# A change to a kernel

A Trainium2 kernel in Tile for eight cores. Each change is traced through the code before it is run; then its result is given, and at the end why.

## The inputs

From the reference program:

~~~python
D_MODEL = 1024
BATCH = 1
SEQ = 512
DEPTH = 2
HEAD_DIM = 64
BLOCK = 128
A_GROUPS = ((128, 1), (512, 4), (2048, 16))
A_HEADS = 8
A_TOTAL_HEADS = len(A_GROUPS) * A_HEADS
B_Q_HEADS = 8
B_KV_HEADS = 2
B_WINDOW = 128
C_HEADS = 8
C_Q_RANK = 256
C_KV_RANK = 128
C_NOPE = 64
C_ROPE = 32
C_V = 64
ROPE_BASE = 10000.0
REL_BUCKETS = 32
REL_MAX_DIST = 2048
N_REL_HEADS = A_TOTAL_HEADS + B_Q_HEADS
N_BRANCH = 3
BRANCH_WIDTH = 512
D_FF = 2816
CONV_WIDTH = 3
ALPHA = (2 * DEPTH) ** 0.25
BETA = (8 * DEPTH) ** -0.25
LN_EPS = 1e-5
RMS_EPS = 1e-6
NEG = -1e30
A_QKV_COLS = len(A_GROUPS) * 3 * A_HEADS * HEAD_DIM
B_Q_COLS = B_Q_HEADS * HEAD_DIM
B_KV_COLS = 2 * B_KV_HEADS * HEAD_DIM
C_DQ_COLS = C_Q_RANK
C_DKV_COLS = C_KV_RANK + C_ROPE
GATE_COLS = N_BRANCH * D_MODEL
D_IN = IN_SPLITS[-1] + GATE_COLS
kernel_name = "hybrid_dilated_swa_mla_convglu_block"
_drawn_inputs = setup_float32
def setup_float32(seed: int = 0) -> dict:
    key = jax.random.key(0)
    ks = jax.random.split(key, 20)
    f32 = jnp.float32
    nrm = lambda k, shape, scale: jax.random.normal(k, shape, f32) * scale
    return {
        'x': jax.random.normal(ks[0], (BATCH, SEQ, D_MODEL), f32),
        'rel_table': nrm(ks[1], (REL_BUCKETS, N_REL_HEADS), 0.2),
        'w_in': nrm(ks[2], (DEPTH, D_MODEL, D_IN), D_MODEL ** -0.5),
        'b_gate': nrm(ks[3], (DEPTH, GATE_COLS), 0.01),
        'sinks': nrm(ks[4], (DEPTH, B_Q_HEADS), 0.5),
        'q_norm_g': 1.0 + nrm(ks[5], (DEPTH, C_Q_RANK), 0.05),
        'kv_norm_g': 1.0 + nrm(ks[6], (DEPTH, C_KV_RANK), 0.05),
        'w_uq': nrm(ks[7], (DEPTH, C_Q_RANK, C_HEADS * (C_NOPE + C_ROPE)), C_Q_RANK ** -0.5),
        'w_ukv': nrm(ks[8], (DEPTH, C_KV_RANK, C_HEADS * (C_NOPE + C_V)), C_KV_RANK ** -0.5),
        'w_branch': nrm(ks[9], (DEPTH, N_BRANCH, BRANCH_WIDTH, D_MODEL), BRANCH_WIDTH ** -0.5 * BETA),
        'w_out': nrm(ks[10], (DEPTH, D_MODEL, D_MODEL), D_MODEL ** -0.5 * BETA),
        'ln1_g': 1.0 + nrm(ks[11], (DEPTH, D_MODEL), 0.05),
        'ln1_b': nrm(ks[12], (DEPTH, D_MODEL), 0.01),
        'w_ffn_up': nrm(ks[13], (DEPTH, D_MODEL, 2 * D_FF), D_MODEL ** -0.5),
        'conv_w': nrm(ks[14], (DEPTH, CONV_WIDTH, 2 * D_FF), CONV_WIDTH ** -0.5),
        'conv_b': nrm(ks[15], (DEPTH, 2 * D_FF), 0.01),
        'w_ffn_down': nrm(ks[16], (DEPTH, D_FF, D_MODEL), D_FF ** -0.5 * BETA),
        'ln2_g': 1.0 + nrm(ks[17], (DEPTH, D_MODEL), 0.05),
        'ln2_b': nrm(ks[18], (DEPTH, D_MODEL), 0.01),
    }
def setup_float32(seed=0):
    import zlib
    import numpy as np
    out = dict(_drawn_inputs(seed))
    spreads = {}
    factors = {'rel_table': 8.0,
     'b_gate': 8.0,
     'sinks': 8.0,
     'q_norm_g': 8.0,
     'kv_norm_g': 8.0,
     'w_uq': 2.96,
     'ln1_b': 3.887,
     'conv_b': 8.0,
     'ln2_b': 4.029}
    for name, (base, spread) in spreads.items():
        noise = np.random.default_rng([zlib.crc32(name.encode()), seed]).standard_normal(out[name].shape)
        drawn = base * np.exp(spread * noise) if base else spread * noise
        out[name] = __import__('jax').numpy.asarray(drawn.astype(out[name].dtype))
    for name, factor in factors.items():
        out[name] = (out[name] * factor).astype(out[name].dtype)
    return out
def setup_inputs():
    return {k: jnp.asarray(v).astype(jnp.bfloat16) for k, v in setup_float32(0).items()}
~~~

## The kernel

This version passes the check below. Parts that the changes do not touch are left out, as marked.

~~~python
import math
import ml_dtypes
import numpy as np
import concourse.bass as bass
from concourse import mybir
BF = mybir.dt.bfloat16
F32 = mybir.dt.float32
HF = mybir.dt.float16
A = mybir.AluOpType
AF = mybir.ActivationFunctionType
AX = mybir.AxisListType.X
G = [list(range(8))]
NEG = -1e30
ALPHA = 4.0 ** 0.25
# ... lines 15 to 18 left out
def _dbg(name, ap):
    pass
# ... lines 21 to 39 left out
def kernel(tc, ins, outs):
    nc = tc.nc
    bf = ml_dtypes.bfloat16
    pid = nc.partition_id()
    sync, vec, act, pool, pe = nc.sync, nc.vector, nc.scalar, nc.gpsimd, nc.tensor
# ... lines 45 to 52 left out
    L = oh_np.shape[1]
    causal_T = np.where(p[None, :] >= p[:, None], 0.0, NEG).astype(np.float32)
    causal_Q = causal_T.T.copy()
    cst_np = np.concatenate([ident_np, np.ones((128, 128), np.float32), perm_np.reshape(128, 512), causal_T, causal_Q,
# ... lines 57 to 65 left out
    rope_q = np.concatenate([np.ones((64, 512), np.float32), np.concatenate([cos, cos], 1).T, np.concatenate([-sin, sin], 1).T], 0)
    rope_q_d = nc.inline_tensor(np.ascontiguousarray(rope_q), name="cst_rq")
    mask4_np = (p[:, None] % 4 == np.arange(4)[None, :]).astype(np.float32) / 16
    mask4_d = nc.inline_tensor(mask4_np, name="cst_m4")
    scratch = nc.dram_tensor("toep", [128, L], BF)
    with tc.sbuf_pool(name="cst", bufs=1) as cp, tc.sbuf_pool(name="wgt", bufs=1) as wp, \
            tc.sbuf_pool(name="sb", bufs=1) as sb, tc.psum_pool(name="ps", bufs=1) as pp:
# ... lines 73 to 78 stand in the diff
        cst = cp.tile([128, cst_np.shape[1]], BF, name="cst")
        sync.dma_start(out=cst[:, 0:256], in_=cst_d[:, 0:256])
        ident = cst[:, 0:128]
        ones = cst[:, 128:256]
        perm = cst[:, 256:768].rearrange("p (b i) -> p b i", b=4)
        cauT = cst[:, 768:896]
        cauQ = cst[:, 896:1024]
        negt = cst[:, 1024:1152]
# ... lines 87 to 93 stand in the diff
        def ld(**kw):
            d = sync.dma_start(**kw)
            if turn[0] is not None:
                after(d, turn[0])
        def load_c(l):
            t = wp.tile([128, 8, 416], BF, name="w_c")
            src = ins["w_in"][l, :, 5376:5792].rearrange("(k p) n -> p k n", p=128)
            for h in range(2):
                ld(out=t[:, 4 * h:4 * h + 4, :], in_=src[:, 4 * h:4 * h + 4, :])
            return t
        def load_in(l):
            src = ins["w_in"][l].rearrange("(k p) n -> p k n", p=128)
            a = lambda g, w: g * 1536 + w * 512 + pid * 64
            bq = 4608 + pid * 64
            bk = 5120 + (pid // 4) * 64
            bv = 5248 + (pid // 4) * 64
# ... lines 110 to 117 left out
        def load_gate(l):
            src = ins["w_in"][l].rearrange("(k p) n -> p k n", p=128)
# ... lines 120 to 125 left out
        def load_cu(l):
            wuq = wp.tile([128, 2, 128], BF, name="w_uq")
            ld(out=wuq[:, :, 0:96], in_=ins["w_uq"][l].rearrange("(k p) n -> p k n", p=128)[:, :, bass.ds(pid * 96, 96)])
            wukv = wp.tile([128, 128], BF, name="w_ukv")
            ld(out=wukv[:], in_=ins["w_ukv"][l][:, bass.ds(pid * 128, 128)])
            return wuq, wukv
        def load_br(l):
            wb = wp.tile([128, 3, 8, 128], BF, name="w_br")
            src = ins["w_branch"][l].rearrange("b (h d) n -> d b h n", d=64)
# ... lines 135 to 137 left out
            wo = wp.tile([128, 8, 128], BF, name="w_o")
            ld(out=wo[:], in_=ins["w_out"][l].rearrange("(k p) n -> p k n", p=128)[:, :, bass.ds(pid * 128, 128)])
            return wb, wo
        def load_ff(l):
            wu = wp.tile([128, 8, 704], BF, name="w_u")
            src = ins["w_ffn_up"][l].rearrange("(k p) n -> p k n", p=128)
            for h in range(2):
                ld(out=wu[:, :, 352 * h:352 * h + 352], in_=src[:, :, bass.ds(pid * 352 + 2816 * h, 352)])
            wd = wp.tile([128, 3, 1024], BF, name="w_d")
# ... lines 147 to 155 left out
        ropek = cp.tile([64, 64], F32, name="ropek")
# ... lines 157 to 161 left out
        w_c = load_c(0)
        sync.dma_start(out=cst[:, 256:1280], in_=cst_d[:, 256:1280])
        w_t = load_in(0)
# ... lines 165 to 173 left out
        nhalf = cp.tile([128, 4], F32, name="nhalf")
# ... lines 175 to 178 left out
        w_g = load_gate(0)
# ... lines 180 to 186 left out
        for l in range(2):
            for h in range(2):
                off = pid * 352 + 2816 * h
# ... lines 190 to 194 left out
        xT = sb.tile([128, 8, 512], HF, name="xT", tag="xT")
# ... lines 196 to 204 left out
        xres = sb.tile([128, 512], F32, name="xres", tag="xres")
        pool.tensor_copy(xres[:], xT[:, bass.ds(pid, 1), :].rearrange("p o t -> p (o t)"))
        rtb = cp.tile([33, 4, 128], BF, name="rtb")
        vec.tensor_copy(rtb[:], rt[:].unsqueeze(2).to_broadcast([33, 4, 128]))
        tv = cp.tile([128, L], BF, name="tv")
        for g in range(4):
            o0, o1 = int(oh_off[g]), int(oh_off[g + 1])
            ps = psum("ps_tv", "g")
# ... lines 213 to 217 left out
        for g in range(4):
            t = cp.tile([128, widths[g]], BF, name=f"bT{g}")
            src = bass.AP(scratch[:, :].tensor, int(oh_off[g]) + 127, [[L - 1, 128], [1, widths[g]]])
            pool.dma_start(out=t[:], in_=src)
            bT.append(t)
        pm = cp.tile([128, 70], F32, name="pm")
# ... lines 224 to 234 stand in the diff
            vec.tensor_copy(pmc[:], ps[:, 0:48])
            vec.tensor_scalar(pmch[:], ps[:, 0:48], 0.5, None, op0=A.mult)
        col = lambda i: pm[:, i:i + 1]
        bQ = []
        def build_bq():
            for g in range(4):
                wide = widths[g] == 256
                t = cp.tile([128, 512 if wide else 128], BF, name=f"bQ{g}")
                ps = psum("ps_bq", "g")
                pe.matmul(ps[:, 0:128], lhsT=bT[g][:, 0:128], rhs=ident, start=True, stop=True)
                if wide:
                    pe.matmul(ps[:, 128:256], lhsT=bT[g][:, 128:256], rhs=ident, start=True, stop=True)
# ... lines 247 to 253 left out
        v0b = cp.tile([128, 4, 2, 65], HF, name="v0b")
        v12 = cp.tile([128, 4, 2, 65], HF, name="v12")
        vC = cp.tile([128, 4, 65], HF, name="vC")
        vec.memset(v0b[:], 1.0)
        vec.memset(v12[:], 1.0)
# ... lines 259 to 274 stand in the diff
            pool.tensor_copy(wuq[:, :, 96:112], wuq[:, :, 80:96])
            pool.tensor_copy(wuq[:, :, 112:128], wuq[:, :, 64:80])
            with tc.collective(replica_groups=G, shared_outs=[ev_c[:]] + [o[:] for o in oev], sems=4, stream="att") as cc:
                s_c, s_o = cc.sems[0], cc.sems[1:]
# ... lines 279 to 306 stand in the diff
                act.copy(chl[:, 0, :], cn[:])
                vec.tensor_tensor(chl[:, 1, :], cn[:], chl[:, 0, :], op=A.subtract)
                ps = psum("ps_ct", "o")
                for j in range(8):
                    pe.matmul(ps[:, 64 * j:64 * j + 64], lhsT=chl[:, j // 4, 128 * (j % 4):128 * (j % 4) + 128], rhs=ident[0:64, 0:64],
                              start=(j == 0), stop=(j == 7), skip_group_check=True)
                vec.tensor_copy(csend[:].rearrange("p a b -> p (a b)"), ps[:])
                inc = cc.remote_dma_broadcast_einops(ev_c[:], csend[:], remote_sem=s_c, repeat="R p a b -> S p a R b")
                cc.wait_inc(s_c, inc, acquire=[ev_c[:]])
                _dbg(f"csend{l}", csend)
                qk = []
                for j in range(4):
# ... lines 319 to 328 stand in the diff
                    qk.append(t)
                q01, k01, q2b, k2b = qk
                xr = xT[:].rearrange("p k (i r) -> p k r i", r=4)
                ps = psum("ps_v", "g")
# ... lines 333 to 346 stand in the diff
                mod4 = lambda t, lo: t[lo:lo + 64, :].rearrange("p (i r) -> p r i", r=4)
                def s_band(q, k, lo, bq, name):
                    out = []
                    for hb in range(2):
                        ps = psum(name)
                        bias = bq[:] if hb == 0 else bq[:, 256:512].unsqueeze(1).to_broadcast([128, 2, 256])
                        pe.matmul(ps[:], lhsT=ident, rhs=bias, start=True, stop=False, skip_group_check=True)
                        for u in range(2):
                            qb = 2 * hb + u
                            lt = q[lo:lo + 64, 128 * qb:128 * qb + 128]
                            if qb == 0:
                                pe.matmul(ps[:, 128:256], lhsT=lt, rhs=k[lo:lo + 64, 0:128], start=False, stop=True, skip_group_check=True)
                            else:
                                pe.matmul(ps[:, 256 * u:256 * u + 256], lhsT=lt, rhs=k[lo:lo + 64, 128 * qb - 128:128 * qb + 128],
                                          start=False, stop=True, skip_group_check=True)
# ... lines 362 to 404 left out
                rq = sb.tile([128, 512], F32, name="rq")
# ... lines 406 to 454 left out
                def shift_a(o, kb, w):
                    o = o.rearrange("p (i r) -> p r i", r=4)
                    for r in range(4):
                        pe.matmul(o[:, r, :], lhsT=stat_bc(nA, r), rhs=id16[:, 32 * kb:32 * kb + w // 4], start=False, stop=True, skip_group_check=True)
                def shift_b(o, kb, w):
                    for u in range(w // 128):
                        pe.matmul(o[:, 128 * u:128 * u + 128], lhsT=stat_bc(mBb, kb + u), rhs=id16, start=False, stop=True, skip_group_check=True)
                if l:
                    nxt(first_p)
                p1 = p_dil(q01, k01, 64, bT[1], nA, "pt1")
                p2 = p_dil(q2b, k2b, 0, bT[2], nA, "pt2")
                p0 = p_band(q01, k01, 0, bT[0], shift_a, "pt0")
                pB = p_band(q2b, k2b, 64, bT[3], shift_b, "ptB")
                th = []
# ... lines 469 to 478 stand in the diff
                    if extra is not None:
                        vec.tensor_tensor(rl[:], po[:, :, 64], extra[:], op=A.add)
                        vec.reciprocal(rl[:], rl[:])
                    else:
                        vec.reciprocal(rl[:], po[:, :, 64])
                    on = sb.tile([128, 4, 64], HF, name=f"on{b}")
                    vec.tensor_tensor(on[:], po[:, :, 0:64], bcast(rl[:], 64), op=A.mult)
                    pt = psum("ps_ot")
                    if mod:
                        for r in range(4):
                            for h in range(2):
                                pe.matmul(pt[64 * h:64 * h + 64, 0:256].rearrange("p (i r) -> p r i", r=4)[:, r, :], lhsT=on[:, r, :],
                                          rhs=ident[:, 64 * h:64 * h + 64], start=(r == 0), stop=True, skip_group_check=True)
                    else:
                        for tb in range(4):
                            h, c = tb // 2, 128 * (tb % 2)
                            pe.matmul(pt[64 * h:64 * h + 64, c:c + 128], lhsT=on[:, tb, :], rhs=ident, start=(tb % 2 == 0), stop=True, skip_group_check=True)
                    vec.tensor_copy(osend[b][:], pt[:, 0:256])
                    inc = cc.remote_dma_broadcast_einops(oev[b][:], osend[b][:], remote_sem=s_o[b], repeat="R p f -> S p R f")
                    cc.wait_inc(s_o[b], inc, acquire=[oev[b][:]])
# ... lines 499 to 521 left out
                for qbs in ((3,), (0, 2), (1,)):
                    ps = psum("ps_sc")
                    off = 0
# ... lines 525 to 529 left out
                    off = 0
# ... lines 531 to 537 left out
                for kbs in ((0,), (1, 3), (2,)):
                    ps = psum("ps_pc")
                    t = sb.tile([128, 512], HF, name=f"pC{kbs[0]}")
                    off = 0
                    for i, kb in enumerate(kbs):
                        n = 512 - 128 * kb
                        for i2, (kk, qq) in enumerate(((kC, qC), (kCl, qC), (kC, qCl))):
                            pe.matmul(ps[:, off:off + n], lhsT=kk[:, 128 * kb:128 * kb + 128], rhs=qq[:, 128 * kb:512],
                                      start=(i == 0 and i2 == 0), stop=False, skip_group_check=True)
                        pe.matmul(ps[:, off:off + 128], lhsT=ident, rhs=cauT, start=False, stop=False, skip_group_check=True)
                        for qb in range(kb, 4):
                            c = off + 128 * (qb - kb)
                            pe.matmul(ps[:, c:c + 128], lhsT=stat_bc(nC, qb), rhs=id16, start=False, stop=True, skip_group_check=True)
                        pC[kb] = t[:, off:off + n]
                        off += n
                    act.activation(t[:, 0:off], ps[:, 0:off], AF.Exp, scale=C_SCALE)
                ps = psum("ps_o", "o")
                po = ps[:, 0:260].rearrange("p (b e) -> p b e", b=4)
                for qb in range(4):
                    for kb in range(qb + 1):
# ... lines 558 to 563 stand in the diff
                for R in range(8):
                    for h in range(2):
                        pe.matmul(pss[h][:, 0:256], lhsT=wb[64 * h:64 * h + 64, b, R, :], rhs=oev[b][64 * h:64 * h + 64, R, :],
                                  start=(R == 0), stop=(R == 7))
                t = sb.tile([128, 512], HF, name=f"prod{b}")
                for h in range(2):
                    vec.scalar_tensor_tensor(t[:, 256 * h:256 * h + 256], th[b][:, 256 * h:256 * h + 256], 1.0, pss[h][:, 0:256], op0=A.add, op1=A.mult)
# ... lines 571 to 577 stand in the diff
                    sl = slice(256 * h, 256 * h + 256)
                    vec.tensor_tensor(ms[:, sl], pr_[2][:, sl], pr_[1][:, sl], op=A.add)
# ... lines 580 to 638 stand in the diff
                    sl = slice(256 * h, 256 * h + 256)
                    for m in range(8):
                        ps = psum("ps_d")
                        for j in range(3):
                            pe.matmul(ps[:, 0:256], lhsT=wd[0:ms_[j], j, 128 * m:128 * m + 128], rhs=hT[j][0:ms_[j], sl], start=(j == 0), stop=(j == 2))
                        if m % 2:
                            vec.tensor_copy(P[h][:, m, :], ps[:, 0:256])
                        else:
# ... lines 647 to 727 stand in the diff
            if W1:
# ... lines 729 to 752 stand in the diff
~~~

## The check

Each version is built for the chip and then run in the instruction-level simulator with its race detector on. The run must end, and the outputs must be finite and agree with the reference within bounds. A version can fail by a data race, a semaphore race, a deadlock, NaN or inf, wrong values, a read of memory that it has not written, or a refusal by the build. The simulator fills memory that was never written with NaN and refuses most reads of bytes that still belong to an earlier tile. Tile gives a tile its slot at its first write; tiles of one tag take their slots in the order in which the code first writes them, while other ready work may be reordered; a deadlock over slots is found when the kernel is built.

## Change 1, to the kernel above

~~~diff
--- before.py
+++ after.py
@@ -73,6 +73,8 @@
         BUFS = {"a": 5, "o": 1, "g": 2}
         def psum(name, tag="a"):
             return pp.tile([128, 512], F32, name=name, tag=tag, bufs=BUFS[tag])
+        def bcast(ap2, n):
+            return ap2.unsqueeze(2).to_broadcast([ap2.shape[0], ap2.shape[1], n])
         def after(dma, ins):
             tc.add_manual_dep(dma.ins, ins.ins.name,
                               mybir.DependencyInfo(mybir.DependencyClass.Sync, mybir.DependencyReason.DATA), reason="load turn")
@@ -87,7 +89,7 @@
         id16 = cst[:, 1152:1280]
         inv_n = cp.tile([128, 1], BF, name="inv_n")[:]
         vec.memset(inv_n, 1.0 / 1024.0)
-        xnat = sb.tile([128, 4, 1024], BF, name="xnat", tag="P")
+        xnat = sb.tile([128, 4, 1024], BF, name="xnat", tag="ev")
         for tb in range(4):
             sync.dma_start(out=xnat[:, tb, :], in_=ins["x"][0, 128 * tb:128 * tb + 128, :])
         turn = [None]
@@ -224,11 +226,38 @@
         pmc = cp.tile([128, 48], F32, name="pmc")
         pmh = cp.tile([128, 6], F32, name="pmh")
         pmch = cp.tile([128, 48], F32, name="pmch")
+        pmb = cp.tile([128, 64], BF, name="pmb")
+        vgb = cp.tile([128, 2, 16, 2], BF, name="vgb")
+        dgc, dgL = {}, {}
+        gbrow = cp.tile([2, 1024], BF, name="gbrow")
+        sync.dma_start(out=gbrow[0:1, :], in_=ins["ln2_g"][1].unsqueeze(0))
+        sync.dma_start(out=gbrow[1:2, :], in_=ins["ln2_b"][1].unsqueeze(0))
+        def diag(eng, l, hf):
+            if l not in dgc:
+                dgc[l] = cp.tile([128, 2, 9, 128], HF, name="dgc")
+            c0 = 12 * (2 * l + hf)
+            eng.tensor_tensor(dgc[l][:, hf, :, :], ident.unsqueeze(1).to_broadcast([128, 9, 128]),
+                              bcast((pmch if hf else pmc)[:, c0:c0 + 9], 128), op=A.mult)
+        def scale_w(eng, dst, src, gi, k0, k1):
+            n = src.shape[2]
+            eng.tensor_tensor(dst[:, k0:k1, :], src[:, k0:k1, :], bcast(pmb[:, gi + k0:gi + k1], n), op=A.mult)
+        def corr_rows(dst, l, which, parts):
+            ps = psum("ps_cr", "g")
+            off = 0
+            for w, c0, c1 in parts:
+                for k in range(8):
+                    pe.matmul(ps[0:2, off:off + c1 - c0], lhsT=vgb[:, which, 8 * l + k, :], rhs=w[:, k, c0:c1],
+                              start=(k == 0), stop=(k == 7), skip_group_check=True)
+                off += c1 - c0
+            act.copy(dst, ps[0:2, 0:off])
         def params_a():
             ps = psum("ps_pm", "g")
             pe.matmul(ps[:, 0:70], lhsT=prA[:], rhs=ident[0:70, 0:70], start=True, stop=True)
             vec.tensor_copy(pm[:], ps[:, 0:70])
             vec.tensor_scalar(pmh[:], ps[:, 64:70], 0.5, None, op0=A.mult)
+            vec.tensor_copy(pmb[:], ps[:, 0:64])
+            vec.tensor_copy(vgb[:, :, :, 0], pmb[:].rearrange("p (w s k) -> p w s k", w=2, s=2)[:, :, 0, :])
+            vec.tensor_copy(vgb[:, :, :, 1], pmb[:].rearrange("p (w s k) -> p w s k", w=2, s=2)[:, :, 1, :])
         def params_b():
             ps = psum("ps_pm", "g")
             pe.matmul(ps[:, 0:48], lhsT=prB[:], rhs=ident[0:48, 0:48], start=True, stop=True)
@@ -259,16 +288,18 @@
         vec.memset(vC[:], 1.0)
         cn = cp.tile([64, 512], F32, name="cn")
         vec.memset(cn[:], 0.0)
-        def bcast(ap2, n):
-            return ap2.unsqueeze(2).to_broadcast([ap2.shape[0], ap2.shape[1], n])
         def stat_bc(m, j):
             return m[:, j:j + 1].to_broadcast([128, 128])
-        def layer(l, xT, xres, W, nxt):
+        def layer(l, X, W, nxt):
             if l:
-                w_c, w_t, w_g, (wuq, wukv), (wb, wo) = (W[k_] for k_ in ("c", "t", "g", "cu", "br"))
+                w_c, w_t, w_g = W["cS"], W["tS"], W["gS"]
+                (wuq, wukv), (wb, wo) = W["cu"], W["br"]
+                xT, xres, rB, rst, msr = X["y"], X["xr"], X["rB"], X["rst"], X["msr"]
+                crow = W["crow"]
             else:
                 w_c, w_t, w_g, (wuq, wukv), (wb, wo), (wu, wd) = W
-            ev_c = sb.tile([128, 8, 8, 64], HF, name="ev_c")
+                xT, xres = X
+            ev_c = sb.tile([128, 8, 8, 64], HF, name="ev_c", tag="ev")
             oev = [sb.tile([128, 8, 256], HF, name=f"oev{b}") for b in range(3)]
             osend = [sb.tile([128, 256], HF, name=f"osend{b}") for b in range(3)]
             csend = sb.tile([128, 8, 64], HF, name="csend")
@@ -279,28 +310,59 @@
                 xo = sb.tile([128, 8, 64], HF, name="xo")
                 pc = psum("ps_c", "o")
                 pst_ = [psum("ps_t") for _ in range(4)] if l else [None] * 4
-                def mm_t(j, k):
-                    pe.matmul(pst_[j][:], lhsT=w_t[j][:, k, :], rhs=xT[:, k, :], start=(k == 0), stop=(k == 7))
-                for k in range(8):
-                    (pool if l else vec).tensor_copy(xo[:, k, :], xT[:, k, bass.ds(pid * 64, 64)])
-                    pe.matmul(pc[0:64, 0:416], lhsT=xo[:, k, :], rhs=w_c[:, k, :], start=(k == 0), stop=(k == 7))
-                    if l:
+                if l:
+                    for h in range(2):
+                        if h:
+                            vec.tensor_copy(xo[:], xT[:, :, bass.ds(pid * 64, 64)])
+                            own = sb.tile([2, 64], HF, name="own")
+                            vec.tensor_copy(own[:], msr[:, bass.ds(pid * 64, 64)])
+                            rown = sb.tile([1, 64], HF, name="rown")
+                            vec.tensor_copy(rown[:], rB[0:1, bass.ds(pid * 64, 64)])
+                            for k in range(8):
+                                pe.matmul(pc[0:64, 0:416], lhsT=xo[:, k, :], rhs=w_c[:, k, :], start=(k == 0), stop=False, skip_group_check=True)
+                            pe.matmul(pc[0:64, 0:416], lhsT=own[:], rhs=crow[:, 0:416], start=False, stop=True, skip_group_check=True)
+                            prm = psum("ps_rm", "g")
+                            for r in range(4):
+                                pe.matmul(prm[:, r:r + 1], lhsT=rB[0:1, :].rearrange("p (i r) -> p r i", r=4)[:, r, :], rhs=ones[0:1, 0:1],
+                                          start=(r == 0), stop=True, skip_group_check=True)
+                            pe.matmul(prm[0:64, 4:5], lhsT=rown[:], rhs=ones[0:1, 0:1], start=False, stop=True, skip_group_check=True)
+                            rm = sb.tile([128, 4], F32, name="rm")
+                            rc = sb.tile([64, 2], F32, name="rc")
+                            vec.tensor_copy(rc[:, 0:1], prm[0:64, 4:5])
+                            vec.tensor_copy(rm[:], prm[:, 0:4])
+                            vec.tensor_tensor(rc[:, 1:2], rc[:, 0:1], rc[:, 0:1], op=A.mult)
+                            rk = sb.tile([64, 64], F32, name="rk")
+                            vec.tensor_scalar(rk[:], ropek[:], rc[:, 0:1], None, op0=A.mult)
                         for j in range(4):
-                            mm_t(j, k)
+                            for k in range(8):
+                                pe.matmul(pst_[j][:, 256 * h:256 * h + 256], lhsT=w_t[j][:, k, :], rhs=xT[:, k, 256 * h:256 * h + 256],
+                                          start=(k == 0 and h == 0), stop=False, skip_group_check=True)
+                    for j in range(4):
+                        pe.matmul(pst_[j][:], lhsT=crow[:, 416 + 128 * j:544 + 128 * j], rhs=msr[:], start=False, stop=True, skip_group_check=True)
+                else:
+                    rk = ropek
+                    for k in range(8):
+                        vec.tensor_copy(xo[:, k, :], xT[:, k, bass.ds(pid * 64, 64)])
+                        pe.matmul(pc[0:64, 0:416], lhsT=xo[:, k, :], rhs=w_c[:, k, :], start=(k == 0), stop=(k == 7))
                 ps = pc
                 ss = sb.tile([64, 2], F32, name="c_ss")
                 junk = sb.tile([64, 256], BF, name="c_junk")
                 act.activation(junk[:], ps[0:64, 0:256], AF.Square, scale=1.0 / 16.0, accum_out=ss[:, 0:1])
                 act.activation(junk[:, 0:128], ps[0:64, 256:384], AF.Square, scale=128.0 ** -0.5, accum_out=ss[:, 1:2])
                 rs = sb.tile([64, 2], F32, name="c_rs")
-                vec.tensor_scalar(ss[:], ss[:], 1e-6, None, op0=A.add)
+                if l:
+                    vec.tensor_scalar(ss[:], ss[:], rc[:, 1:2], 1e-6, op0=A.mult, op1=A.add)
+                else:
+                    vec.tensor_scalar(ss[:], ss[:], 1e-6, None, op0=A.add)
                 pool.tensor_tensor(rs[:], ss[:], nhalf[0:64, 0:2], op=A.pow)
+                if l:
+                    vec.tensor_scalar(rs[:], rs[:], rc[:, 0:1], None, op0=A.mult)
                 vec.scalar_tensor_tensor(cn[:, 0:256], ps[0:64, 0:256], rs[:, 0:1], gqk[:, l, 0:256], op0=A.mult, op1=A.mult)
                 vec.scalar_tensor_tensor(cn[:, 256:384], ps[0:64, 256:384], rs[:, 1:2], gqk[:, l, 256:384], op0=A.mult, op1=A.mult)
                 kr = sb.tile([64, 2, 32], F32, name="c_kr")
-                vec.tensor_tensor(kr[:, 0, :], ps[0:64, 384:416], ropek[:, 0:32], op=A.mult)
-                vec.tensor_tensor(kr[:, 1, 0:16], ps[0:64, 400:416], ropek[:, 32:48], op=A.mult)
-                vec.tensor_tensor(kr[:, 1, 16:32], ps[0:64, 384:400], ropek[:, 48:64], op=A.mult)
+                vec.tensor_tensor(kr[:, 0, :], ps[0:64, 384:416], rk[:, 0:32], op=A.mult)
+                vec.tensor_tensor(kr[:, 1, 0:16], ps[0:64, 400:416], rk[:, 32:48], op=A.mult)
+                vec.tensor_tensor(kr[:, 1, 16:32], ps[0:64, 384:400], rk[:, 48:64], op=A.mult)
                 vec.tensor_tensor(cn[:, 448:480], kr[:, 0, :], kr[:, 1, :], op=A.add)
                 vec.tensor_copy(cn[:, 480:512], cn[:, 448:480])
                 chl = sb.tile([64, 2, 512], HF, name="chl")
@@ -319,10 +381,12 @@
                     if not l:
                         pst_[j] = psum("ps_t")
                         for k in range(8):
-                            mm_t(j, k)
+                            pe.matmul(pst_[j][:], lhsT=w_t[j][:, k, :], rhs=xT[:, k, :], start=(k == 0), stop=(k == 7))
                     ps = pst_[j]
                     t = sb.tile([128, 512], HF, name=f"qk{j}")
-                    if j % 2 == 0:
+                    if l:
+                        vec.scalar_tensor_tensor(t[:], ps[:], 1.0 if j % 2 else 0.125, rB[:], op0=A.mult, op1=A.mult)
+                    elif j % 2 == 0:
                         act.activation(t[:], ps[:], AF.Copy, scale=0.125)
                     else:
                         vec.tensor_copy(t[:], ps[:])
@@ -333,14 +397,27 @@
                 for tb in range(4):
                     for k in range(8):
                         pe.matmul(ps[:, 128 * tb:128 * tb + 128], lhsT=xT[:, k, 128 * tb:128 * tb + 128], rhs=w_t[4][:, k, :],
-                                  start=(k == 0), stop=(k == 7))
-                vec.tensor_copy(v0b[:, :, :, 0:64], ps[:].rearrange("p (t w d) -> p t w d", t=4, w=2))
+                                  start=(k == 0), stop=(k == 7 and not l))
+                    if l:
+                        pe.matmul(ps[:, 128 * tb:128 * tb + 128], lhsT=msr[:, 128 * tb:128 * tb + 128], rhs=crow[:, 928:1056], start=False, stop=True)
+                vps = ps[:].rearrange("p (t w d) -> p t w d", t=4, w=2)
+                if l:
+                    vec.tensor_tensor(v0b[:, :, :, 0:64], vps, rst[:].unsqueeze(2).unsqueeze(3).to_broadcast([128, 4, 2, 64]), op=A.mult)
+                else:
+                    vec.tensor_copy(v0b[:, :, :, 0:64], vps)
                 ps = psum("ps_v", "g")
                 for r in range(4):
                     for k in range(8):
                         pe.matmul(ps[:, 128 * r:128 * r + 128], lhsT=xr[:, k, r, :], rhs=w_t[5][:, k, :],
-                                  start=(k == 0), stop=(k == 7))
-                act.copy(v12[:, :, :, 0:64], ps[:].rearrange("p (t w d) -> p t w d", t=4, w=2))
+                                  start=(k == 0), stop=(k == 7 and not l))
+                    if l:
+                        pe.matmul(ps[:, 128 * r:128 * r + 128], lhsT=msr[:].rearrange("p (i r) -> p r i", r=4)[:, r, :], rhs=crow[:, 1056:1184],
+                                  start=False, stop=True)
+                vps = ps[:].rearrange("p (t w d) -> p t w d", t=4, w=2)
+                if l:
+                    vec.tensor_tensor(v12[:, :, :, 0:64], vps, rm[:].unsqueeze(2).unsqueeze(3).to_broadcast([128, 4, 2, 64]), op=A.mult)
+                else:
+                    act.copy(v12[:, :, :, 0:64], vps)
                 if not l:
                     build_bq()
                     params_a()
@@ -469,10 +546,28 @@
                 for b in range(3):
                     ps = psum("ps_g", "g")
                     for k in range(8):
-                        pe.matmul(ps[:], lhsT=w_g[b][:, k, :], rhs=xT[:, k, :], start=(k == 0), stop=(k == 7))
+                        pe.matmul(ps[:], lhsT=w_g[b][:, k, :], rhs=xT[:, k, :], start=(k == 0), stop=(k == 7 and not l))
                     t = sb.tile([128, 512], HF, name=f"th{b}")
-                    act.activation(t[:], ps[:], AF.Tanh, scale=0.5, bias=pmh[:, 3 * l + b:3 * l + b + 1])
+                    gsrc = ps
+                    if l:
+                        pe.matmul(ps[:], lhsT=crow[:, 1184 + 128 * b:1312 + 128 * b], rhs=msr[:], start=False, stop=True)
+                        gsrc = t
+                        vec.tensor_tensor(t[:], ps[:], rB[:], op=A.mult)
+                    act.activation(t[:], gsrc[:], AF.Tanh, scale=0.5, bias=pmh[:, 3 * l + b:3 * l + b + 1])
                     th.append(t)
+                if l:
+                    wu, wd = W["ff"]
+                    diag(pool, 1, 0)
+                    diag(pool, 1, 1)
+                    dgL[0] = wp.tile([128, 8, 128], HF, name="dgL", tag="w_t0")
+                    pool.tensor_tensor(dgL[0][:], ident.unsqueeze(1).to_broadcast([128, 8, 128]), bcast(pmb[:, 40:48], 128), op=A.mult)
+                else:
+                    params_b()
+                    diag(pool, 0, 0)
+                    diag(vec, 0, 1)
+                wuS = wp.tile([128, 8, 704], HF, name="wuS")
+                for q_ in range(2):
+                    scale_w(pool, wuS, wu, 8 * l, 2 * q_, 2 * q_ + 2)
                 def finish(ps, extra, b, mod):
                     po = ps[:, 0:260].rearrange("p (b e) -> p b e", b=4)
                     rl = sb.tile([128, 4], F32, name=f"rl{b}")
@@ -558,6 +653,9 @@
                         c = 128 * (qb - kb)
                         pe.matmul(po[:, qb, :], lhsT=pC[kb][:, c:c + 128], rhs=vC[:, kb, :], start=(qb == 0 and kb == 0), stop=True, skip_group_check=True)
                 finish(ps, None, 2, False)
+            crow_u = wp.tile([2, 704], HF, name="crow_u")
+            for hf in range(2):
+                corr_rows(crow_u[:, 352 * hf:352 * hf + 352], l, 0, [(wu, 352 * hf, 352 * hf + 352)])
             pr_ = []
             for b in range(3):
                 pss = [psum("ps_b") for _ in range(2)]
@@ -571,7 +669,7 @@
                 if b == 1:
                     vec.tensor_tensor(t[:], t[:], pr_[0][:], op=A.add)
                 pr_.append(t)
-            mev = [sb.tile([128, 8, 256], HF, name=f"mev{h}") for h in range(2)]
+            mev = [sb.tile([128, 8, 256], HF, name=f"mev{h}", tag=f"md{h}") for h in range(2)]
             ms = sb.tile([128, 512], HF, name="ms")
             with tc.collective(replica_groups=G, shared_outs=[m[:] for m in mev], sems=2, stream="mrg") as cc:
                 for h in range(2):
@@ -580,59 +678,65 @@
                     inc = cc.remote_dma_broadcast_einops(mev[h][:], ms[:, sl], remote_sem=cc.sems[h], repeat="R p f -> S p R f")
                     cc.wait_inc(cc.sems[h], inc, acquire=[mev[h][:]])
             _dbg(f"ms{l}", ms)
+            for q_ in range(2):
+                scale_w(vec, wuS, wu, 8 * l, 4 + 2 * q_, 6 + 2 * q_)
             def mix(h, ps):
                 for k in range(8):
                     pe.matmul(ps[:, 0:256], lhsT=wo[:, k, :], rhs=mev[h][:, k, :], start=(k == 0), stop=(k == 7))
-            x1T, x1 = norm(l, 0, mix, xres, 2.0 * ALPHA, 4e-5)
-            _dbg(f"x1T{l}", x1T)
-            if l:
-                wu, wd = W["ff"]
+            N1 = norm(l, 0, mix, xres, 2.0 * ALPHA, 4e-5)
             ms_ = (128, 128, 96)
             hT = [sb.tile([128, 512], HF, name=f"hT{j}") for j in range(3)]
             up = {}
-            def mm_u(j, hf, k):
-                c0, m = 352 * hf + 128 * j, ms_[j]
-                return pe.matmul(up[j, hf][0:m, :], lhsT=wu[:, k, c0:c0 + m], rhs=x1T[:, k, :], start=(k == 0), stop=(k == 7))
-            def conv(j, hf, t, c0, c1):
-                m, ps, pc_ = ms_[j], up[j, hf], (pmch if hf else pmc)
-                cw = lambda tap: pc_[0:m, 12 * (2 * l + hf) + 3 * tap + j:12 * (2 * l + hf) + 3 * tap + j + 1]
-                act.activation(t[0:m, c0:c1], ps[0:m, c0:c1], AF.Identity, scale=cw(2), bias=cw(3))
-                for tap, d in ((1, 1), (0, 2)):
-                    a = max(c0, d)
-                    vec.scalar_tensor_tensor(t[0:m, a:c1], ps[0:m, a - d:c1 - d], cw(tap), t[0:m, a:c1], op0=A.mult, op1=A.add)
-            def glu(j, cv, c0, c1):
+            U = [sb.tile([128, 2, 514], HF, name=f"U{j}") for j in range(3)]
+            for u_ in U:
+                pool.memset(u_[:, :, 0:2], 0.0)
+            y1, rB1, msr1 = N1["y"], N1["rB"], N1["msr"]
+            def mains(j, h):
                 m = ms_[j]
-                tg = sb.tile([128, 512], HF, name="tg", tag=f"tg{j % 2}")
-                act.activation(tg[0:m, c0:c1], cv[0][0:m, c0:c1], AF.Tanh, scale=0.5)
-                vec.tensor_tensor(cv[1][0:m, c0:c1], cv[0][0:m, c0:c1], cv[1][0:m, c0:c1], op=A.mult)
-                vec.scalar_tensor_tensor(hT[j][0:m, c0:c1], tg[0:m, c0:c1], 1.0, cv[1][0:m, c0:c1], op0=A.add, op1=A.mult)
-            if not l:
-                params_b()
-            for hf in range(2):
-                up[0, hf] = psum("ps_u")
-            first_u = None
-            for k in range(8):
+                ps = up[j, h] = psum("ps_u")
+                first = None
                 for hf in range(2):
-                    i_ = mm_u(0, hf, k)
-                    first_u = first_u or i_
-            for j in (1, 2):
-                for hf in (1, 0):
-                    up[j, hf] = psum("ps_u")
+                    c0 = 352 * hf + 128 * j
                     for k in range(8):
-                        mm_u(j, hf, k)
-            for j in range(2):
-                cv = [sb.tile([128, 512], HF, name=f"cv{hf}", tag=f"cv{hf}{j}") for hf in range(2)]
+                        i_ = pe.matmul(ps[0:m, 256 * hf:256 * hf + 256], lhsT=wuS[:, k, c0:c0 + m], rhs=y1[:, k, 256 * h:256 * h + 256],
+                                       start=(hf == 0 and k == 0), stop=False, skip_group_check=True)
+                        first = first or i_
                 for hf in range(2):
-                    conv(j, hf, cv[hf], 0, 512)
-                glu(j, cv, 0, 512)
-            cv = [sb.tile([128, 512], HF, name=f"cv{hf}", tag=f"cv{hf}0") for hf in range(2)]
-            conv(2, 1, cv[1], 0, 512)
-            for h in range(2):
-                conv(2, 0, cv[0], 256 * h, 256 * h + 256)
-                glu(2, cv, 256 * h, 256 * h + 256)
+                    c0 = 352 * hf + 128 * j
+                    pe.matmul(ps[0:m, 256 * hf:256 * hf + 256], lhsT=crow_u[:, c0:c0 + m], rhs=msr1[:, 256 * h:256 * h + 256],
+                              start=False, stop=True, skip_group_check=True)
+                vec.tensor_tensor(U[j][0:m, :, 2 + 256 * h:258 + 256 * h], ps[0:m, :].rearrange("p (a t) -> p a t", a=2),
+                                  rB1[0:m, 256 * h:256 * h + 256].unsqueeze(1).to_broadcast([m, 2, 256]), op=A.mult)
+                return first
+            def conv_glu(j, h):
+                m = ms_[j]
+                ps = psum("ps_k", "g")
+                for hf in range(2):
+                    for tap in range(3):
+                        c0 = 256 * h + tap
+                        pe.matmul(ps[0:m, 256 * hf:256 * hf + 256], lhsT=dgc[l][0:m, hf, 3 * tap + j, 0:m], rhs=U[j][0:m, hf, c0:c0 + 256],
+                                  start=(hf == 0 and tap == 0), stop=(tap == 2), skip_group_check=True)
+                bg, bv = 24 * l + 9 + j, 24 * l + 21 + j
+                tg = sb.tile([128, 256], HF, name="tg", tag=f"tg{(j + h) % 2}")
+                gg = sb.tile([128, 256], HF, name="gg", tag=f"gg{(j + h) % 2}")
+                act.activation(tg[0:m, :], ps[0:m, 0:256], AF.Tanh, scale=0.5, bias=pmch[0:m, bg:bg + 1])
+                act.activation(gg[0:m, :], ps[0:m, 0:256], AF.Identity, bias=pmc[0:m, bg:bg + 1])
+                vec.scalar_tensor_tensor(gg[0:m, :], tg[0:m, :], 1.0, gg[0:m, :], op0=A.add, op1=A.mult)
+                vec.scalar_tensor_tensor(hT[j][0:m, 256 * h:256 * h + 256], ps[0:m, 256:512], pmch[0:m, bv:bv + 1], gg[0:m, :], op0=A.add, op1=A.mult)
+            for j in range(3):
+                mains(j, 0)
+            first_u = mains(0, 1)
+            conv_glu(0, 0)
+            mains(1, 1)
+            conv_glu(1, 0)
+            mains(2, 1)
+            for j, h in ((2, 0), (0, 1), (1, 1), (2, 1)):
+                conv_glu(j, h)
             if l == 0:
                 nxt(first_u)
-            dev = [sb.tile([128, 8, 256], HF, name=f"dev{h}") for h in range(2)]
+                for j in range(4):
+                    scale_w(pool, W1["tS"][j], W1["t"][j], 32, 0, 8)
+            dev = [sb.tile([128, 8, 256], HF, name=f"dev{h}", tag=f"md{h}") for h in range(2)]
             P = [sb.tile([128, 8, 256], HF, name=f"P{h}", tag=f"oev{h}") for h in range(2)]
             with tc.collective(replica_groups=G, shared_outs=[d[:] for d in dev], sems=2, stream="dwn") as cc:
                 for h in range(2):
@@ -647,81 +751,95 @@
                             act.copy(P[h][:, m, :], ps[:, 0:256])
                     inc = cc.remote_dma_broadcast_einops(dev[h][:], P[h][:], remote_sem=cc.sems[h], rearrange="R p S f -> S p R f")
                     cc.wait_inc(cc.sems[h], inc, acquire=[dev[h][:]])
+            if l == 0:
+                for h in range(2):
+                    scale_w(vec, W1["cS"], W1["c"], 32, 4 * h, 4 * h + 4)
+                for j in (4, 5):
+                    scale_w(vec, W1["tS"][j], W1["t"][j], 32, 0, 8)
+                cr = W1["crow"]
+                corr_rows(cr[:, 0:416], 0, 1, [(W1["c"], 0, 416)])
+                corr_rows(cr[:, 416:928], 0, 1, [(w, 0, 128) for w in W1["t"][0:4]])
+                corr_rows(cr[:, 928:1440], 0, 1, [(w, 0, 128) for w in W1["t"][4:6] + W1["g"][0:2]])
+                corr_rows(cr[:, 1440:1568], 0, 1, [(W1["g"][2], 0, 128)])
             def down(h, ps):
                 for k in range(8):
                     pe.matmul(ps[:, 0:256], lhsT=ident, rhs=dev[h][:, k, :], start=(k == 0), stop=(k == 7))
-            return norm(l, 1, down, x1, ALPHA, 1e-5)
+            N2 = norm(l, 1, down, N1["xr"], ALPHA, 1e-5)
+            if l == 0:
+                W1["gS"] = [sb.tile([128, 8, 128], HF, name=f"w_gS{b}", tag=f"U{b}") for b in range(3)]
+                for b in range(3):
+                    scale_w(pool, W1["gS"][b], W1["g"][b], 32, 0, 8)
+            return N2
         def norm(l, which, part, xres, alpha, eps):
-            yev = sb.tile([128, 8, 512], HF, name="yev")
-            stev = sb.tile([128, 8, 8], F32, name="stev")
+            last = l == 1 and which == 1
+            yev = sb.tile([128, 8, 512], HF, name=f"yev{which}", tag="xT" if which else "ev")
+            stev = [sb.tile([128, 8, 4], F32, name=f"stev{h}") for h in range(2)]
             yb = sb.tile([128, 512], HF, name="yb")
             sq = sb.tile([128, 512], BF, name="sq")
-            st = sb.tile([128, 8], F32, name="st")
-            def send_y(h):
-                sl = slice(256 * h, 256 * h + 256)
-                inc = cc.remote_dma_broadcast_einops(yev[:, :, sl], yb[:, sl], remote_sem=cc.sems[h], repeat="R p f -> S p R f")
-                cc.wait_inc(cc.sems[h], inc, acquire=[yev[:, :, sl]])
-            with tc.collective(replica_groups=G, shared_outs=[yev[:], stev[:]], sems=3, stream=f"ln{which}") as cc:
-                pst = psum("ps_st", "o")
+            with tc.collective(replica_groups=G, shared_outs=[yev[:], stev[0][:], stev[1][:]], sems=4, stream=f"ln{which}") as cc:
                 for h in range(2):
                     sl = slice(256 * h, 256 * h + 256)
                     ps = psum("ps_y")
                     part(h, ps)
                     vec.scalar_tensor_tensor(yb[:, sl], xres[:, sl], alpha, ps[:, 0:256], op0=A.mult, op1=A.add)
+                    inc = cc.remote_dma_broadcast_einops(yev[:, :, sl], yb[:, sl], remote_sem=cc.sems[h], repeat="R p f -> S p R f")
+                    cc.wait_inc(cc.sems[h], inc, acquire=[yev[:, :, sl]])
                     act.activation(sq[:, sl], yb[:, sl], AF.Square)
+                    pst = psum("ps_st", "o")
                     for u in range(2):
                         tb = 2 * h + u
-                        pe.matmul(pst[:, tb:tb + 1], lhsT=yb[:, 128 * tb:128 * tb + 128], rhs=inv_n, start=(tb == 0), stop=True, skip_group_check=True)
-                        pe.matmul(pst[:, 4 + tb:5 + tb], lhsT=sq[:, 128 * tb:128 * tb + 128], rhs=inv_n, start=False, stop=True, skip_group_check=True)
-                    if h == 0:
-                        send_y(0)
-                vec.tensor_copy(st[:], pst[:, 0:8])
-                inc = cc.remote_dma_broadcast_einops(stev[:], st[:], remote_sem=cc.sems[2], repeat="R p f -> S p R f")
-                cc.wait_inc(cc.sems[2], inc, acquire=[stev[:]])
-                send_y(1)
-            tot = sb.tile([128, 8], F32, name="tot")
-            vec.tensor_reduce(tot[:], stev[:].rearrange("p r c -> p c r"), axis=AX, op=A.add)
-            mu = sb.tile([128, 4], HF, name="mu")
-            vec.tensor_copy(mu[:], tot[:, 0:4])
-            var = sb.tile([128, 4], F32, name="var")
-            vec.tensor_tensor(var[:], tot[:, 0:4], tot[:, 0:4], op=A.mult)
-            vec.tensor_tensor(var[:], tot[:, 4:8], var[:], op=A.subtract)
-            vec.tensor_scalar(var[:], var[:], 0.0, eps, op0=A.max, op1=A.add)
-            rstd = sb.tile([128, 4], HF, name="rstd")
-            pool.tensor_tensor(rstd[:], var[:], nhalf[:], op=A.pow)
-            psM = psum("ps_bm", "g")
-            for j in range(4):
-                pe.matmul(psM[:, 128 * j:128 * j + 128], lhsT=stat_bc(mu, j), rhs=ident, start=(j == 0), stop=True, skip_group_check=True)
-            muB = sb.tile([128, 512], HF, name="muB")
-            act.copy(muB[:], psM[:])
-            psR = psum("ps_br", "g")
-            for j in range(4):
-                pe.matmul(psR[:, 128 * j:128 * j + 128], lhsT=stat_bc(rstd, j), rhs=ident, start=(j == 0), stop=True, skip_group_check=True)
-            rB = sb.tile([128, 512], HF, name="rB")
-            act.copy(rB[:, 0:256], psR[:, 0:256])
-            vec.tensor_copy(rB[:, 256:512], psR[:, 256:512])
-            last = l == 1 and which == 1
-            gi, bi = 32 * which + 8 * l, 32 * which + 16 + 8 * l
-            xo = sb.tile([128, 8, 512], HF, name="xn", tag="xT" if which else "x1T")
-            for k in range(8):
-                vec.tensor_tensor(yev[:, k, :], yev[:, k, :], muB[:], op=A.subtract)
-            for k in range(8):
-                vec.tensor_tensor(yev[:, k, :], yev[:, k, :], rB[:], op=A.mult)
-                if k % 3 == 2:
-                    vec.tensor_scalar(xo[:, k, :], yev[:, k, :], col(gi + k), col(bi + k), op0=A.mult, op1=A.add)
-                else:
-                    act.activation(xo[:, k, :], yev[:, k, :], AF.Identity, scale=col(gi + k), bias=col(bi + k))
+                        pe.matmul(pst[:, u:u + 1], lhsT=yb[:, 128 * tb:128 * tb + 128], rhs=inv_n, start=(u == 0), stop=True, skip_group_check=True)
+                    for u in range(2):
+                        tb = 2 * h + u
+                        pe.matmul(pst[:, 2 + u:3 + u], lhsT=sq[:, 128 * tb:128 * tb + 128], rhs=inv_n, start=False, stop=True, skip_group_check=True)
+                    st = sb.tile([128, 4], F32, name=f"st{h}")
+                    vec.tensor_copy(st[:], pst[:, 0:4])
+                    inc = cc.remote_dma_broadcast_einops(stev[h][:], st[:], remote_sem=cc.sems[2 + h], repeat="R p f -> S p R f")
+                    cc.wait_inc(cc.sems[2 + h], inc, acquire=[stev[h][:]])
+            rB = sb.tile([128, 512], HF, name=f"rB{which}")
+            nmuB = sb.tile([128, 512], HF, name="nmuB")
+            rst = sb.tile([128, 4], F32, name=f"rst{which}")
+            msr = sb.tile([2, 512], HF, name=f"msr{which}")
+            for h in range(2):
+                sl = slice(256 * h, 256 * h + 256)
+                tot = sb.tile([128, 4], F32, name=f"tot{h}")
+                vec.tensor_reduce(tot[:], stev[h][:].rearrange("p r c -> p c r"), axis=AX, op=A.add)
+                var = sb.tile([128, 2], F32, name=f"var{h}")
+                vec.tensor_tensor(var[:], tot[:, 0:2], tot[:, 0:2], op=A.mult)
+                vec.tensor_tensor(var[:], tot[:, 2:4], var[:], op=A.subtract)
+                vec.tensor_scalar(var[:], var[:], 0.0, eps, op0=A.max, op1=A.add)
+                msd = sb.tile([128, 2, 2], HF, name=f"msd{h}")
+                vec.tensor_scalar(msd[:, :, 0], tot[:, 0:2], -1.0, None, op0=A.mult)
+                rh = sb.tile([128, 2], HF, name=f"rh{h}")
+                pool.tensor_tensor(rh[:], var[:], nhalf[:, 0:2], op=A.pow)
+                vec.tensor_tensor(msd[:, :, 1], var[:], rh[:], op=A.mult)
+                vec.tensor_copy(rst[:, 2 * h:2 * h + 2], rh[:])
+                psr = psum("ps_row", "o")
+                for u in range(2):
+                    pe.matmul(psr[0:2, 128 * u:128 * u + 128], lhsT=msd[:, u, :], rhs=ident, start=(u == 0), stop=True, skip_group_check=True)
+                vec.tensor_copy(msr[:, sl], psr[0:2, 0:256])
+                if last:
+                    continue
+                psb = psum("ps_bm", "g")
+                for u in range(2):
+                    pe.matmul(psb[:, 128 * u:128 * u + 128], lhsT=stat_bc(rh, u), rhs=ident, start=(u == 0), stop=True, skip_group_check=True)
+                act.copy(rB[:, sl], psb[:, 0:256])
+                for u in range(2):
+                    pe.matmul(psb[:, 256 + 128 * u:384 + 128 * u], lhsT=msd[:, u, 0:1].to_broadcast([128, 128]), rhs=ident,
+                              start=False, stop=True, skip_group_check=True)
+                act.copy(nmuB[:, sl], psb[:, 256:512])
             xr = None
             if not last:
+                gi, bi = 32 * which + 8 * l, 32 * which + 16 + 8 * l
                 gb = sb.tile([128, 2], F32, name="gb")
                 pool.tensor_copy(gb[:, 0:1], pm[:, bass.ds(pid + gi, 1)])
                 pool.tensor_copy(gb[:, 1:2], pm[:, bass.ds(pid + bi, 1)])
                 xr = sb.tile([128, 512], F32, name="xr", tag="xres" if which else "x1r")
-                tt = sb.tile([128, 512], F32, name="xrt")
-                pool.tensor_tensor(tt[:], yb[:], muB[:], op=A.subtract)
+                tt = sb.tile([128, 512], F32, name="xrt", tag="rq")
+                pool.tensor_tensor(tt[:], yb[:], nmuB[:], op=A.add)
                 pool.tensor_tensor(tt[:], tt[:], rB[:], op=A.mult)
                 pool.tensor_scalar(xr[:], tt[:], gb[:, 0:1], gb[:, 1:2], op0=A.mult, op1=A.add)
-            return xo, xr
+            return dict(y=yev, xr=xr, rB=rB, rst=rst, msr=msr)
         W = (w_c, w_t, w_g, w_cu, w_br, w_ff)
         W1 = {}
         def load_mid(ins_):
@@ -729,24 +847,28 @@
                 return
             turn[0] = ins_
             W1["c"], W1["t"], W1["g"], W1["cu"], W1["br"] = load_c(1), load_in(1), load_gate(1), load_cu(1), load_br(1)
+            W1["cS"] = wp.tile([128, 8, 416], HF, name="w_cS")
+            W1["tS"] = [wp.tile([128, 8, 128], HF, name=f"w_tS{j}") for j in range(6)]
+            W1["crow"] = wp.tile([2, 1568], HF, name="crow")
         def load_late(ins_):
             if "ff" in W1:
                 return
             turn[0] = ins_
             W1["ff"] = load_ff(1)
-        xT, xres = layer(0, xT, xres, W, load_mid)
-        _dbg("x2T0", xT)
-        xT, xres = layer(1, xT, xres, W1, load_late)
-        _dbg("x2T1", xT)
-        on = sb.tile([128, 4, 1024], BF, name="xout", tag="P")
+        N = layer(0, (xT, xres), W, load_mid)
+        N = layer(1, N, W1, load_late)
+        on = sb.tile([128, 4, 1024], BF, name="xout", tag="ev")
         for tb in range(4):
             for hf in range(2):
                 ps = psum("ps_f")
                 for k in range(4):
-                    pe.matmul(ps[:, 128 * k:128 * k + 128], lhsT=xT[:, 4 * hf + k, 128 * tb:128 * tb + 128], rhs=ident,
-                              start=(k == 0), stop=True, skip_group_check=True)
+                    pe.matmul(ps[:, 128 * k:128 * k + 128], lhsT=N["y"][:, 4 * hf + k, 128 * tb:128 * tb + 128], rhs=dgL[0][:, 4 * hf + k, :],
+                              start=(k == 0), stop=False, skip_group_check=True)
+                pe.matmul(ps[:], lhsT=N["msr"][:, 128 * tb:128 * tb + 128], rhs=gbrow[:, 512 * hf:512 * hf + 512],
+                          start=False, stop=True, skip_group_check=True)
+                o_, r_ = on[:, tb, 512 * hf:512 * hf + 512], N["rst"][:, tb:tb + 1]
                 if hf:
-                    vec.tensor_copy(on[:, tb, 512 * hf:512 * hf + 512], ps[:])
+                    vec.tensor_scalar(o_, ps[:], r_, None, op0=A.mult)
                 else:
-                    act.copy(on[:, tb, 512 * hf:512 * hf + 512], ps[:])
+                    act.activation(o_, ps[:], AF.Copy, scale=r_)
             sync.dma_start(out=outs[0][0, 128 * tb:128 * tb + 128, :], in_=on[:, tb, :])
~~~

### Trace

1. The hunks, in order.
 - `bcast` moves up, and `xnat` takes tag "ev".
 - New cp tiles are `pmb`, `vgb`, `dgc`, `gbrow`. New helpers are `diag`, `scale_w`, `corr_rows` (PSUM "g").
 - `layer` takes a dict X, and `ev_c` takes tag "ev".
 - The layer 1 projection runs in token halves plus a K=2 `crow` matmul, with `prm`, `rm`, `rc`, `rk` new.
 - The qk, v and gate results are scaled by `rB`, `rst`, `rm`.
 - `wuS`, `crow_u`, `dgL` (tag "w_t0") and `U` are new. The conv becomes matmuls, and `mev`/`dev` share "md{h}".
 - Layer 0's tail builds cS, tS, crow and gS (tag "U{b}").
 - `norm` returns raw y with statistics per half: 4 semaphores, yev in "ev" or "xT", `tt` in "rq".
 - The output uses `dgL`, `gbrow`, `rst`.

2. Is the folded algebra right? LN gives r·(y−mu)·g+b, so the product with W is r·(y·gW − mu·ΣgW + sd·ΣbW), with sd=1/r. `msd[:, :, 0]` is −mu, and `msd[:, :, 1]` is var·var^-0.5 = sd. `psr[0:2, ...]` transposes them to rows 0 and 1. `vgb` must then hold g in column 0 and b in column 1. The split `(w s k)` with 2,2,16 puts column 32·which+16·s+8l+k there, the same index as `gi` and `bi`. The rows match.

3. Are the `crow` offsets consistent? The fills are 0:416, 416:928, 928:1440 (t4, t5, g0, g1) and 1440:1568 (g2). The reads are 0:416; 416+128j up to 928; 928:1056; 1056:1184; 1184+128b, ending at 1568 for b=2. They agree. `W1["t"][4:6] + W1["g"][0:2]` needs two lists; the returning lines are left out.

4. PSUM bits, first `corr_rows`. Each part starts with `start=(k == 0)` in the shared bank. The Trainium skill's PSUM page says first_mm clears bits over the bank in the written quadrants, not data. Earlier parts are already complete, so they survive.
 - `pst_[j]`: start only at h=0, k=0. The h=1 columns find clear bits and overwrite at k=0, then add. The final `crow` matmul spans 512 columns with every bit set, so it adds.
 - `prm`: r=0 starts, and columns 1 to 4 overwrite on clear bits. Good for `prm[0:64, 4:5]` as well.
 - `psb`: columns 256:512 are written after `act.copy(rB[:, sl], psb[:, 0:256])` in code order. That is one bank touched by two engines, but one tensor, so Tile orders it by bank. The bits there are still clear from u=0's start.
 - `mains`: start at hf=0, k=0 and hf=1 overwrites. For m=96 it covers three quadrants, and all accesses are 0:m.

5. Layer 1 latent path. `rc[:, 0:1]` is r of the own 64 tokens, via `rown` from row 0 of rB, which carries r in every partition. Then ss·r²+1e-6, the power −0.5, and `rs` times r: this equals the RMS norm of r·pc. `rk` scales ropek by r for the rope columns. `v12` needs r of token 4i+r at partition i; the strided lhsT gives exactly that in column r of `rm`. `v0b` uses `rst[:, tb]` for token 128tb+p. Correct.

6. Conv by matmul. U column 2+t holds token t. Tap 2 at h=0 reads 2:258, the current token; tap 0 reads 0:256, so t=0 meets the memset zeros. At h=1, tap 0 reads 256:512, that is tokens 254 onward, written by both `mains` calls. All of `mains(j,1)` precede `conv_glu(j,1)`. `dgc` index 3·tap+j with base 12(2l+hf) equals the old `cw(tap)`. Biases 24l+9+j and 24l+21+j equal the old tap-3 entries. The value branch uses pmch for both weight and bias, so the half factor of silu is applied once. K is 0:m on both operands, so rows 96 to 127 of j=2 are not read.

7. Are the values written before the first read? pmb and vgb come from `params_a()` in layer 0, ahead of `scale_w`. `params_b()` now precedes `diag(pool, 0, 0)`. For l=1, `nxt(first_p)` stands before `wu, wd = W["ff"]`. cS, tS and crow tiles are made in `load_mid`, which `nxt(first_u)` calls before their `scale_w`. gS is complete before layer 1. `mains` reads wuS: k 0:4 from pool, 4:8 from vec, all filled.

8. Slots, tag "ev": xnat, ev_c, yev0, ev_c, yev0, xout, each first written after the previous one's uses in the code (y1's last reader is `mains(2,1)`). Tag "xT": xT, yev1 of layer 0, yev1 of layer 1; the gates read the second long before the third arrives. "U{b}": U, gS, U; the layer 1 memset waits for gates that do not depend on it. "w_t0": W1["t"][0] is read by `scale_w` and `corr_rows` in layer 0, before dgL. "md{h}": mev is read by `mix` before dev arrives. "rq", "dgc" and wuS alternate likewise. No cycle appears.

9. Could remote data land in a peer's live "ev" slot? yev remains in `shared_outs`, which names the receiving tile to the collective as ev_c and mev are named. The new order sends y of h=0 and h=1, then statistics, each with its own one of 4 semaphores and its own `acquire`. Every core issues a half before waiting for it, so no crossed wait arises.

10. Dead tiles: with `last`, rB and nmuB are made and never written, and N["rB"] is not read afterward. A tile gets its slot only at first write, so nothing is read there. What the builder does with an untouched tile is not printed.

11. Legality. Pool operands (pmb, pmc, var, wu, U) are all SBUF. Every new vector instruction has at most one PSUM input. Two-SBUF inputs start at partition 0. The 1-row and 2-row matmuls start at partition 0 on both sides. `AF.Copy` with an AP scale: ACTIVATE takes a [P,1] scale operand.

12. Output: y·diag(g), with pmb 40:48 being ln2_g of layer 1, plus msr times gbrow (−mu·g + sd·b), times rst. Right.

13. Space. Added: tS 12288, cS 6656, wuS 11264, dgc 4608, U 6168, crow, crow_u and gbrow 6592, about 47.5 KB. Removed: three 8 KB buffers, 8 KB by mev/dev sharing, cv 4 KB, xrt 2 KB and small ones, near 39 KB. Growth is about 9 KB; the total cannot be formed from the printed lines.

14. Weighing: no fault found. The riskiest new access is the reuse of "ev" and "xT" as remote targets, closed by `shared_outs=[yev[:], stev[0][:], stev[1][:]]` with `acquire=[yev[:, :, sl]]`. What remains is space and fp16 rounding of the folded weights, where sums are in fp32 PSUM and the residual stays F32. The forecast is a pass.

Verdict before the run: it passes the check (chance of passing: 77 in 100).

### Result

The version passed the check.

## Why change 1 passed

A near version read memory that it had not written, or went out of bounds:

~~~text
concourse.bass_interp.WorkerFailure: Worker process crashed during simulation: 1 (exit code 1), 5 (exit code 1), 6 (exit code 1), 7 (exit code 1), 8 (exit code 1)
Worker 1 raised RuntimeError: Attempt to read data for psum tensor ps_rm_1708 (id: 119) accessed memory that's potentially conflicting with
- ps_bm_1600 (line 75, id: 111)
(The other workers' errors are in this exception's `raised`, and on stderr.)
~~~

From that version to this one:

~~~diff
--- before.py
+++ after.py
@@ -323,8 +323,8 @@
                             pe.matmul(pc[0:64, 0:416], lhsT=own[:], rhs=crow[:, 0:416], start=False, stop=True, skip_group_check=True)
                             prm = psum("ps_rm", "g")
-                            pe.matmul(prm[0:64, 4:5], lhsT=rown[:], rhs=ones[0:1, 0:1], start=True, stop=True, skip_group_check=True)
                             for r in range(4):
                                 pe.matmul(prm[:, r:r + 1], lhsT=rB[0:1, :].rearrange("p (i r) -> p r i", r=4)[:, r, :], rhs=ones[0:1, 0:1],
-                                          start=False, stop=True, skip_group_check=True)
+                                          start=(r == 0), stop=True, skip_group_check=True)
+                            pe.matmul(prm[0:64, 4:5], lhsT=rown[:], rhs=ones[0:1, 0:1], start=False, stop=True, skip_group_check=True)
                             rm = sb.tile([128, 4], F32, name="rm")
                             rc = sb.tile([64, 2], F32, name="rc")
~~~

The easiest place to break is `prm`, a "g" slot whose bank earlier held another tile. The Trainium skill's PSUM page states the rule: a start matmul clears written bits only over the bank and the 32-partition quadrants that its output touches, and a later matmul without start adds wherever a bit is still set.

In this version the start is on r=0, whose output `prm[:, r:r + 1]` covers 128 partitions, so all four quadrants are cleared. Columns 1 to 3, and then `prm[0:64, 4:5]` with `start=False`, meet clear bits and overwrite.

The near version put the start on `prm[0:64, 4:5]`, which clears quadrants 0 and 1 only. All four r matmuls then ran without start over 128 partitions. In partitions 64 to 127 the bits were still those of the slot's earlier tile. `ps_bm` writes 512 columns on all partitions, so its bits were set there and the matmuls would add to its data.

The message names `ps_rm` against `ps_bm`, which fits. It does not name the instruction: likely the accumulating r matmul. On a chip (not run) the rule gives `rm` stale sums in partitions 64 to 127.

The trace in hindsight. Step 4 decided it: "r=0 starts, and columns 1 to 4 overwrite on clear bits". It is true, but it leaves out that r=0 spans all four quadrants and column 4 only two, which is what separates the two versions; step 14 ranked a different access as riskiest.

Step 9, "sends y of h=0 and h=1, then statistics", is false: the loop sends y, then statistics, for each half in turn.

Step 13, "Growth is about 9 KB", is false: the listed items give 47576 − 38912 = 8664 bytes, but the second rB (1024) and two msr tiles (2048) are missing, so at least 11736.

Step 1, "`layer` takes a dict X", holds for layer 1 only: layer 0 is passed the tuple `(xT, xres)`.

Step 8's "w_t0" rests on left-out lines of `load_in`. The pass settles the doubts over space and rounding in the check.

To carry over. When matmuls of different partition heights share a PSUM bank, check that the one carrying start is issued first and covers every 32-partition quadrant that the later no-start matmuls write.
